# Window-attention scores issued early into a joined pair of PSUM banks, with the last value product and the diagonal step moved and the first state product dropped

A Trainium2 kernel in raw Bass, reviewed for correctness before it was run.

## The reference

~~~python
import math
import jax, jax.numpy as jnp
from jax import lax
import numpy as np
D_MODEL = 1024
BATCH = 1
SEQ = 2048
DEPTH = 1
DEC_BATCH = 8
DEC_SEQ = 1
PAST_LEN = 2048
PAGE_SIZE = 128
HEAD_DIM_A = 64
N_HEADS_A = D_MODEL // 128
N_KV_A = N_HEADS_A // 4
GROUP_A = N_HEADS_A // N_KV_A
WIDTH_A = N_HEADS_A * HEAD_DIM_A
WINDOW = 128
BLOCK_Q = 128
ROT_DIM = HEAD_DIM_A // 4
ROPE_THETA = 500000.0
HEAD_DIM_B = 128
N_HEADS_B = D_MODEL // 256
WIDTH_B = N_HEADS_B * HEAD_DIM_B
CHUNK_B = 64
EPS = 1e-6
PROJ_SIZES = [WIDTH_A, N_KV_A * HEAD_DIM_A, N_KV_A * HEAD_DIM_A, WIDTH_A,
              WIDTH_B, WIDTH_B, WIDTH_B, WIDTH_B]
D_IN = sum(PROJ_SIZES)
SPLIT_POINTS = [int(s) for s in np.cumsum(PROJ_SIZES)[:-1]]
kernel_name = 'hybrid_swa_sink_hgrn2_gated_merge_adaln_step'
def rms_norm(x, g):
    xf = x.astype(jnp.float32)
    y = xf * lax.rsqrt(jnp.mean(xf * xf, axis=-1, keepdims=True) + EPS)
    return (y * g.astype(jnp.float32)).astype(x.dtype)
def rope_partial(x, pos0):
    T = x.shape[1]
    pos = (pos0 + jnp.arange(T)).astype(jnp.float32)
    inv = jnp.power(ROPE_THETA, -jnp.arange(0, ROT_DIM, 2, dtype=jnp.float32) / ROT_DIM)
    ang = pos[:, None] * inv[None, :]
    cos = jnp.cos(ang)[None, :, None, :]
    sin = jnp.sin(ang)[None, :, None, :]
    xr = x[..., :ROT_DIM].astype(jnp.float32)
    x1, x2 = xr[..., :ROT_DIM // 2], xr[..., ROT_DIM // 2:]
    rot = jnp.concatenate([x1 * cos - x2 * sin, x2 * cos + x1 * sin], axis=-1).astype(x.dtype)
    return jnp.concatenate([rot, x[..., ROT_DIM:]], axis=-1)
def window_attention(q, k_all, v_all, pos0, sinks):
    B, T, H, d = q.shape
    blk = math.gcd(T, BLOCK_Q)
    nb = T // blk
    span = WINDOW + blk
    idx = (jnp.arange(nb) * blk)[:, None] + jnp.arange(span)[None, :]
    kb = k_all[:, idx]
    vb = v_all[:, idx]
    qb = q.reshape(B, nb, blk, N_KV_A, GROUP_A, d)
    s = jnp.einsum('bnikgd,bnjkd->bnkgij', qb, kb).astype(jnp.float32) * (d ** -0.5)
    tq = pos0 + jnp.arange(T).reshape(nb, blk)
    tk = pos0 - WINDOW + idx
    rel = tq[:, :, None] - tk[:, None, :]
    valid = (rel >= 0) & (rel < WINDOW) & (tk[:, None, :] >= 0)
    s = jnp.where(valid[None, :, None, None], s, -jnp.inf)
    sink = sinks.astype(jnp.float32).reshape(N_KV_A, GROUP_A)[None, None, :, :, None, None]
    m = jnp.maximum(jnp.max(s, axis=-1, keepdims=True), sink)
    p = jnp.exp(s - m)
    p = p / (jnp.sum(p, axis=-1, keepdims=True) + jnp.exp(sink - m))
    o = jnp.einsum('bnkgij,bnjkd->bnikgd', p.astype(v_all.dtype), vb)
    return o.reshape(B, T, H * d)
def hgrn2_chunked(q, log_f, k, v, s0):
    B, T, H, DK = q.shape
    C = math.gcd(T, CHUNK_B)
    n = T // C
    to_chunks = lambda a: a.reshape(B, n, C, H, a.shape[-1]).swapaxes(0, 1)
    xs = (to_chunks(q), to_chunks(log_f), to_chunks(k), to_chunks(v))
    causal = jnp.tril(jnp.ones((C, C), dtype=bool))
    def step(S, inp):
        qc, gc, kc, vc = inp
        L = jnp.cumsum(gc, axis=1)
        o_inter = jnp.einsum('bchk,bhkv->bchv', qc * jnp.exp(L), S)
        diff = L[:, :, None] - L[:, None, :]
        decay = jnp.exp(jnp.where(causal[None, :, :, None, None], diff, -jnp.inf))
        A = jnp.einsum('bihk,bjhk,bijhk->bhij', qc, kc, decay)
        o_intra = jnp.einsum('bhij,bjhv->bihv', A, vc)
        Lc = L[:, -1]
        S_new = jnp.exp(Lc)[..., None] * S + jnp.einsum(
            'bjhk,bjhv->bhkv', kc * jnp.exp(Lc[:, None] - L), vc)
        return S_new, o_inter + o_intra
    s_fin, o = lax.scan(step, s0, xs)
    o = o.swapaxes(0, 1).reshape(B, T, H, v.shape[-1])
    return o, s_fin
def mixer_layer(x, c, k_buf, v_buf, s0, pos0, lb, w_ada, b_ada, norm_g, w_in,
                q_norm_g, k_norm_g, sinks, o_norm_g, w_merge, b_merge,
                w_proj_a, w_proj_b, w_out):
    B, T, _ = x.shape
    mod = c @ w_ada + b_ada
    shift, scale, gate = jnp.split(mod[:, None, :], 3, axis=-1)
    h = rms_norm(x, norm_g) * (1 + scale) + shift
    proj = h @ w_in
    qa, ka, va, za, qb, fb, ib, zb = jnp.split(proj, SPLIT_POINTS, axis=-1)
    qa = rope_partial(rms_norm(qa.reshape(B, T, N_HEADS_A, HEAD_DIM_A), q_norm_g), pos0)
    ka = rope_partial(rms_norm(ka.reshape(B, T, N_KV_A, HEAD_DIM_A), k_norm_g), pos0)
    va = va.reshape(B, T, N_KV_A, HEAD_DIM_A)
    k_all = jnp.concatenate([k_buf.astype(ka.dtype), ka], axis=1)
    v_all = jnp.concatenate([v_buf.astype(va.dtype), va], axis=1)
    ya = window_attention(qa, k_all, v_all, pos0, sinks) * jax.nn.silu(za)
    zf = fb.reshape(B, T, N_HEADS_B, HEAD_DIM_B).astype(jnp.float32)
    lbh = lb.reshape(N_HEADS_B, HEAD_DIM_B)
    log_f = jnp.log(lbh + (1 - lbh) * jax.nn.sigmoid(zf))
    k_in = (1 - lbh) * jax.nn.sigmoid(-zf)
    o, s_new = hgrn2_chunked(qb.reshape(B, T, N_HEADS_B, HEAD_DIM_B).astype(jnp.float32), log_f, k_in,
                             ib.reshape(B, T, N_HEADS_B, HEAD_DIM_B).astype(jnp.float32),
                             s0.astype(jnp.float32))
    yb = rms_norm(o, o_norm_g).astype(x.dtype).reshape(B, T, WIDTH_B) * jax.nn.silu(zb)
    g_a, g_b = jnp.split(jax.nn.sigmoid(h @ w_merge + b_merge), 2, axis=-1)
    y = g_a * (ya @ w_proj_a) + g_b * (yb @ w_proj_b)
    out = x + gate * (y @ w_out)
    return out, k_all[:, -WINDOW:], v_all[:, -WINDOW:], s_new.astype(x.dtype)
def setup_inputs(seed: int = 0) -> dict:
    key = jax.random.key(seed)
    ks = jax.random.split(key, 24)
    f32 = jnp.float32
    nrm = lambda k, shape, s: jax.random.normal(k, shape, f32) * s
    D = D_MODEL
    return {
        'x_prompt': nrm(ks[0], (BATCH, SEQ, D), 1.0),
        'x_sample': nrm(ks[1], (DEC_BATCH, DEC_SEQ, D), 1.0),
        'cache_win_k': nrm(ks[2], (DEPTH, DEC_BATCH, WINDOW, N_KV_A, HEAD_DIM_A), 1.0),
        'cache_win_v': nrm(ks[3], (DEPTH, DEC_BATCH, WINDOW, N_KV_A, HEAD_DIM_A), 1.0),
        'state_hgrn': nrm(ks[4], (DEPTH, DEC_BATCH, N_HEADS_B, HEAD_DIM_B, HEAD_DIM_B), 0.3),
        'c_prompt': nrm(ks[5], (BATCH, D), 1.0),
        'c_sample': nrm(ks[6], (DEC_BATCH, D), 1.0),
        'w_ada': nrm(ks[7], (DEPTH, D, 3 * D), 0.5 * D ** -0.5),
        'b_ada': nrm(ks[8], (DEPTH, 3 * D), 0.02),
        'norm_g': 1.0 + nrm(ks[9], (DEPTH, D), 0.05),
        'w_in': nrm(ks[10], (DEPTH, D, D_IN), D ** -0.5),
        'q_norm_g': 1.0 + nrm(ks[11], (DEPTH, HEAD_DIM_A), 0.05),
        'k_norm_g': 1.0 + nrm(ks[12], (DEPTH, HEAD_DIM_A), 0.05),
        'sinks': nrm(ks[13], (DEPTH, N_HEADS_A), 0.5),
        'lb_logits': nrm(ks[14], (DEPTH + 1, WIDTH_B), 0.5),
        'o_norm_g': 1.0 + nrm(ks[15], (DEPTH, HEAD_DIM_B), 0.05),
        'w_merge': nrm(ks[16], (DEPTH, D, 2 * D), D ** -0.5),
        'b_merge': nrm(ks[17], (DEPTH, 2 * D), 0.1),
        'w_proj_a': nrm(ks[18], (DEPTH, WIDTH_A, D), WIDTH_A ** -0.5),
        'w_proj_b': nrm(ks[19], (DEPTH, WIDTH_B, D), WIDTH_B ** -0.5),
        'w_out': nrm(ks[20], (DEPTH, D, D), D ** -0.5),
    }
def reference(x_prompt, x_sample, cache_win_k, cache_win_v, state_hgrn, c_prompt, c_sample,
              w_ada, b_ada, norm_g, w_in, q_norm_g, k_norm_g, sinks, lb_logits, o_norm_g,
              w_merge, b_merge, w_proj_a, w_proj_b, w_out):
    lb_all = jnp.cumsum(jax.nn.softmax(lb_logits.astype(jnp.float32), axis=0), axis=0)
    xp, xs = x_prompt, x_sample
    bp = x_prompt.shape[0]
    kp_l, vp_l, sp_l, ks_l, vs_l, ss_l = [], [], [], [], [], []
    for l in range(DEPTH):
        params = (w_ada[l], b_ada[l], norm_g[l], w_in[l], q_norm_g[l], k_norm_g[l], sinks[l],
                  o_norm_g[l], w_merge[l], b_merge[l], w_proj_a[l], w_proj_b[l], w_out[l])
        zero_buf = jnp.zeros((bp, WINDOW, N_KV_A, HEAD_DIM_A), xp.dtype)
        zero_state = jnp.zeros((bp, N_HEADS_B, HEAD_DIM_B, HEAD_DIM_B), jnp.float32)
        xp, kp, vp, sp = mixer_layer(xp, c_prompt, zero_buf, zero_buf, zero_state, 0, lb_all[l], *params)
        xs, kq, vq, sq = mixer_layer(xs, c_sample, cache_win_k[l], cache_win_v[l], state_hgrn[l],
                                     PAST_LEN, lb_all[l], *params)
        kp_l.append(kp); vp_l.append(vp); sp_l.append(sp)
        ks_l.append(kq); vs_l.append(vq); ss_l.append(sq)
    return (xp, xs, jnp.stack(kp_l), jnp.stack(vp_l), jnp.stack(sp_l),
            jnp.stack(ks_l), jnp.stack(vs_l), jnp.stack(ss_l))
_drawn_inputs = setup_inputs
def setup_inputs(seed=0):
    import zlib
    import numpy as np
    out = dict(_drawn_inputs(seed))
    spreads = {}
    factors = {'q_norm_g': 27.185, 'sinks': 200.0, 'o_norm_g': 5.297, 'b_merge': 6.126}
    for name, (base, spread) in spreads.items():
        noise = np.random.default_rng([zlib.crc32(name.encode()), seed]).standard_normal(out[name].shape)
        drawn = base * np.exp(spread * noise) if base else spread * noise
        out[name] = __import__('jax').numpy.asarray(drawn.astype(out[name].dtype))
    for name, factor in factors.items():
        out[name] = (out[name] * factor).astype(out[name].dtype)
    return out
~~~

## The kernel before

This version passed the check below.

Parts that the change does not touch are left out, as marked.

~~~python
import numpy as np
import concourse.bass as bass
from concourse import mybir
from contextlib import ExitStack
F32, F32R, I32, U8 = mybir.dt.float32, mybir.dt.float32r, mybir.dt.int32, mybir.dt.uint8
ALU, ACT, AX = mybir.AluOpType, mybir.ActivationFunctionType, mybir.AxisListType
D, SEQ, NS = 1024, 2048, 8
TB, NIT = 512, 4
P, KT, NT = 128, D // 128, TB // 128
HB = 4
DH, G, M4 = 64, 2, 4
EPS = 1e-6
NEG = -1e30
C_QA, C_KA, C_VA, C_ZA, C_QB, C_FB, C_IB, C_ZB = 0, 512, 640, 768, 1280, 1792, 2304, 2816
V_ADA, V_NG, V_BM, V_LB0, V_LB1, V_OG, NV = 0, 24, 32, 48, 52, 56, 57
def _merges():
    out = [(c, j) for j in range(4) for c in ("ga", "gb")]
    for j in range(8):
        out += [("pa", j), ("pb", j)] + ([("ga", j + 2), ("gb", j + 2)] if 1 < j < 6 else [])
    return out
UNITS = ([("B", t) for t in range(NT)] + [("A", t) for t in range(NT)] + [("za", m) for m in range(4)]
         + [("f", h) for h in range(4)] + [("qb", h) for h in range(4)] + [("ib", t) for t in range(NT)] + [("zb", h) for h in range(4)]
         + _merges()
         + [(o, t) for o in ("o0", "o1") for t in range(NT)])
NU = len(UNITS)
UIX = {u: n for n, u in enumerate(UNITS)}
OUT_COLS = {"o0": (0, 4), "o1": (4, 4)}
BLOCKS = ([("q", 3), ("k", 0), ("v", 0)] + [("q", m) for m in range(3)] + [("za", m) for m in range(4)]
# ... lines 29 to 31 left out
NB = len(BLOCKS)
BIX = {u: n for n, u in enumerate(BLOCKS)}
NSLOT, NRAW = 6, 3
SLOT = [n % NSLOT for n in range(22)] + [4, 5, 2, 3]
# ... lines 36 to 49 left out
FIRST_UNIT, FINAL_UNIT = {}, {}
for _u in range(NU):
    for _b in unit_blocks(_u):
        FIRST_UNIT.setdefault(_b, _u)
        FINAL_UNIT[_b] = _u
GROUPS = {0: [["q3", "k0", "v0"], ["q0", "q1", "q2"], ["za0", "za1", "za2", "za3"], ["f0", "f1", "f2", "f3"],
              ["qb0", "qb1", "qb2", "qb3"], ["ib0", "ib1", "ib2", "ib3"], ["zb0", "zb1", "zb2", "zb3"],
              ["ga0", "gb0", "ga1", "gb1"], ["ga2", "gb2", "ga3", "gb3"], ["ga4", "gb4", "ga5", "gb5"],
              ["ga6", "gb6", "ga7", "gb7"]],
          1: [["pa0", "pa1"], ["pa2", "pa3"], ["pa4", "pa5"], ["pa6", "pa7"],
              ["out0", "out1", "out2", "out3"], ["out4", "out5", "out6", "out7"]]}
GROUPS = {it: [[BIX[(n[:-1], int(n[-1]))] for n in g] for g in gs] for it, gs in GROUPS.items()}
EARLY = {BIX[n]: v for n, v in {("q", 3): .5, ("k", 0): .5, ("v", 0): 1, ("q", 0): 2, ("q", 1): 2.5,
                                ("q", 2): 3}.items()}
OUT_AT = (56.5, 57.5, 58, 59.5, 60.5, 61, 61.5, 62.5)
S_AT, PV_AT = (18, 20, 22, 25, 27, 30, 32, 35), (24, 29, 34, 38)
TILED = S_AT + PV_AT + tuple(range(42, 56, 2))
SPOT, HOLDER, ATTACH, BURST_AT, PAIR = [], [], {}, {}, {}
COST = {"A": 3, "B": 3, "pa": 2, "pb": 2}
BEGIN = [0]
for _u in range(NIT * NU):
    BEGIN.append(BEGIN[-1] + COST.get(UNITS[_u % NU][0], 4))
IDEAL, _due = [0] * (NIT * NB), []
for _n in reversed(range(NIT * NB)):
    _t = BEGIN[NU * (_n // NB) + FIRST_UNIT[_n % NB]] - 7
    _due.append(min([_t] + [_t_ - 2.75 for _t_ in _due[-1:]]))
    IDEAL[_n] = max([_u for _u in range(NIT * NU) if BEGIN[_u + 1] <= _due[-1]] + [0])
_holder, _prev = {}, -1
for _n in range(NIT * NB):
    _it, _b = divmod(_n, NB)
    kind, j = BLOCKS[_b]
    if SLOT[_b] >= NSLOT:
        _holder[SLOT[_b]] = _it * NU + UIX[("pa", 7)]
    _spot = max([SPOT[-1] if SPOT else -1, _n - NRAW if _n < 8 else -1, _holder.get(SLOT[_b], -1),
                 int(IDEAL[_n]) if _n >= 8 else -1])
    if _n - NRAW in BURST_AT and _n >= 8:
        _spot = max(_spot, int(BURST_AT[_n - NRAW] + .5))
    assert _spot < _it * NU + FIRST_UNIT[_b], (_n, _spot)
    SPOT.append(_spot)
    HOLDER.append(_holder.get(SLOT[_b], -1))
    ATTACH.setdefault(_spot, []).append(_n)
    _holder[SLOT[_b]] = _it * NU + FINAL_UNIT[_b]
    if (_n, _b) in [(_n, b) for g in GROUPS.get(_it, []) for b in g]:
        _prev = max(_prev + .5, _spot + 1, NU + 29.5 if _it else 0)
        if _n in EARLY:
            _prev = EARLY[_n]
        if kind == "out":
            _prev = NU + OUT_AT[j]
        elif not _it and _n not in EARLY and 2 * _prev not in TILED and 2 * _prev + 1 in TILED:
            _prev += .5
        BURST_AT[_n] = _prev
        _g = [g for g in GROUPS[_it] if _b in g][0]
        if _g.index(_b) % 2 and _b - 1 in _g:
            PAIR[_n], BURST_AT[_n - 1] = _n - 1, _prev
        assert kind in ("q", "k", "v", "out") or _prev < _it * NU + FIRST_UNIT[_b] + (1 if _n in EARLY else 0), (_n, _prev)
SIDE, USES, BANK, PARTS = {}, {b: [] for b in ("XA", "XB", "XC", "XD")}, {}, {}
def put(it, u, hf, task, a, bank=None, key=None):
    SIDE.setdefault((it, u, hf), []).append((task, a, bank, key or (it, task, a)))
for _t in range(NT):
    BANK[(-1, "xT", _t)] = "XB" if _t % 2 else "XA"
    USES[BANK[(-1, "xT", _t)]].append((-1, "xT", _t))
SAMPLE_SLOT = {}
BAND = 160
def at_half(it, n, *rest):
    put(it, n // 2, n % 2, *rest)
put(0, 0, 0, "xturn", 3)
for it in range(NIT):
    if it == 0:
        put(0, 3, 0, "gm", 0, "XA")
        put(0, 4, 1, "late", 0)
        put(0, 8, 0, "gb", 0, "XB")
        put(0, 8, 1, "gS", 0, "XC")
        put(0, 30, 0, "srow", 0)
    if it < 2:
        for _n, _g in enumerate(GROUPS[it]):
            for _b in _g:
                _s = BURST_AT[it * NB + _b] - it * NU
                if it * NB + _b in PAIR.values():
                    continue
                put(it, int(_s), int(2 * _s) % 2, "bu", _b, "XD", (it, "sg", _n))
            SAMPLE_SLOT[(it, _n)] = _s
    put(it, 2 if it else 20, 0, "at0", 0)
    for _t in range(NT):
        put(it, 2 + _t, 0, "qtB", _t, "XB" if _t % 2 else "XA")
        put(it, 6 + _t, 0, "qtA", _t, "XB" if _t % 2 else "XA")
    put(it, 3, 1, "rsk", 0)
    put(it, 5, 1, "kt", 0, "XA")
    put(it, 7, 1, "rsq", 0)
    for _n in range(8):
        at_half(it, S_AT[_n], "S", _n, "XA")
        at_half(it, S_AT[_n] + 1, "norm", _n)
    for _t in range(NT):
        at_half(it, PV_AT[_t], "PVa", _t, "XA")
        at_half(it, PV_AT[_t], "PV", _t, "XB")
        if _t < 3:
            at_half(it, PV_AT[_t], "turn", 2 * _t + 2)
    if it == 0:
        put(0, 20, 0, "dg", 3, "XA", (0, "dg", 0))
    else:
        for _h in range(HB):
            at_half(it, (35, 38, 38, 40)[_h], "dg", _h, "XC", (it, "dg", 0))
    for _l in range(7):
        at_half(it, 42 + 2 * _l, "level", _l, "XA" if _l % 2 else "XB")
    for _t in range(NT):
        put(it, 28 + _t, 0, "KT", _t, "XC")
        put(it, 28 + _t, 1, "o", _t, "XB")
        put(it, 28 + _t, 1, "st", _t, "XA")
    put(it, 32, 0, "onorm", 0)
    for _t in range(NT):
        at_half(it, 67 + _t, "yT", _t, "XB" if _t % 2 else "XA")
    if it < NIT - 1:
        for _n, _t in enumerate((2, 3, 0, 1)):
            put(it, (40, 41, 46, 47)[_n], 1, "xst", _t)
        put(it, 50, 1, "rstd", 0)
        put(it, 52, 1, "bc", 0, "XA")
        for _n in range(4):
            put(it, (54, 56, 59, 60)[_n], 1, "xm", _n)
            put(it, (57, 58, 61, 62)[_n], 1, "hh", _n)
    if it == 0:
        for _n in range(11):
            _s = SAMPLE_SLOT[(0, _n)] + 1
            put(0, int(_s), int(2 * _s) % 2, "sy" if _n in (0, 1, 5) else "sx", _n, "XC")
        put(0, 33, 0, "sQ", 0, "XC")
        for _r in range(2):
            _u = (43, 52)[_r]
            put(0, _u, 0, "sT", _r, "XC"), put(0, _u + 1, 1, "sS", _r, "XC"), put(0, _u + 3, 0, "snorm", _r)
            put(0, _u + 4, 1, "sP", _r, "XC"), put(0, _u + 6, 0, "sO", _r, "XC")
    if it == 1:
        for _b in range(NS):
            put(1, _b + 1, 0, "vB", _b, "XD")
            put(1, _b + 2, 0, "so", _b, "XC", (1, "so", 0))
        put(1, 10, 1, "srms", 0)
        put(1, 13, 0, "soss", 0, "XC")
        for _n in range(6):
            _s = SAMPLE_SLOT[(1, _n)] + 1
            put(1, int(_s), int(2 * _s) % 2, "sx", _n, "XC")
            if _n >= 4:
                _s += 1 + (_n == 4)
                put(1, int(_s), int(2 * _s) % 2, "sOT", _n - 4, "XC")
for it in range(NIT):
    for u in range(NU):
        for hf in (0, 1):
            for _task, _a, _bank, _key in SIDE.get((it, u, hf), []):
                if _bank:
                    if _key not in BANK:
                        BANK[_key] = _bank
                        USES[_bank].append(_key)
                    PARTS.setdefault(_key, []).append((_task, _a))
USE = {key: n for b in USES for n, key in enumerate(USES[b])}
AFTER_SCORES = {UIX[("f", 0)]: (UIX[("f", 0)], 1), UIX[("f", 1)]: (UIX[("f", 1)], 1), UIX[("f", 3)]: (UIX[("f", 3)] + 1, 0)}
SUMMED = {a: n + 1 for n, a in enumerate((2, 3, 6, 7, 8, 9, 10))}
TH = {(c, j): j for c in ("za", "f", "zb") for j in range(4)}
# ... lines 202 to 209 left out
SEMS = (["D0_full", "D1_full", "D0_free", "D1_free"] + [f"X{c}_{w}" for c in "ABCD" for w in ("full", "free")]
# ... lines 211 to 220 left out
class Eng:
# ... lines 222 to 242 left out
    def full(self, *key):
        self.wait_ge(f"{BANK[key]}_full", USE[key] + 1)
    def freed(self, *key):
        self.wait_ge(f"{BANK[key]}_free", USE[key] + 1)
    def free(self, ins, *key):
        self.done(ins, f"{BANK[key]}_free", USE[key] + 1)
def build(nc, A, O):
    ctx = ExitStack()
    with ctx:
        def sb(name, shape, dt=F32):
            return ctx.enter_context(nc.sbuf_tensor(name, shape, dt))
# ... lines 254 to 276 left out
        for n in ("hi", "lo"):
            first = ExitStack()
            first.enter_context(nc.sbuf_tensor(f"six_{n}", [P, NSLOT * KT * P], F32))
            half = first.enter_context(nc.sbuf_tensor(f"s_st_{n}", [P, NS // 2, HB * P], F32))
# ... lines 281 to 289 left out
        AT = R1[:, :].rearrange("p (h n) -> p h n", h=HB)
# ... lines 291 to 294 left out
        PT = R23[:, M4 * BAND:3 * M4 * BAND].rearrange("p (g m k) -> p g m k", g=G, m=M4)
# ... lines 296 to 306 left out
        rowsS = first.enter_context(nc.sbuf_tensor("rowsS", [8, 1280], F32))
# ... lines 308 to 319 left out
        sza = first.enter_context(nc.sbuf_tensor("silu_za", [P, 4, TB], F32))
        ibtok = first.enter_context(nc.sbuf_tensor("ibtok", [P, NT, HB * P], F32))
# ... lines 322 to 324 left out
        xr = first.enter_context(nc.sbuf_tensor("xr", [P, NT, D], F32))
# ... lines 326 to 328 left out
        qq = first.enter_context(nc.sbuf_tensor("qq", [P, HB, TB], F32))
        ff = first.enter_context(nc.sbuf_tensor("ff", [P, HB, TB], F32))
        kk = first.enter_context(nc.sbuf_tensor("kk", [P, HB, TB], F32))
        qT = first.enter_context(nc.sbuf_tensor("qT_or_szb", [P, M4, TB], F32))
# ... lines 333 to 353 left out
        smx, ses, ssum = small(4)[0:8], small(4)[0:8], small(4)[0:8]
        sS = sb("smS", [P, 768])
        def part(n, start=[0]):
            a = sS[:, start[0]:start[0] + n]
            start[0] += n
            return a
        fS, kS, qS, zaS, zbS, thS = (part(32).rearrange("p (h b) -> p h b", b=NS) for _ in range(6))
        thg = part(128).rearrange("p (c b) -> p c b", b=NS)
        qz_o, pTs = part(64), part(32)
        qz = qz_o.rearrange("p (b g m) -> p b g m", b=NS, g=G)
        oT = qz_o.rearrange("p (k b) -> p k b", b=NS)
        sq8, sqa, sqb, sqc = (part(10)[0:8] for _ in range(4))
        tS = part(64).rearrange("p (h b) -> p h b", b=NS)
        red = part(64).rearrange("p (s c b) -> p s c b", s=2, b=NS)
        pb = {}
        for b, w in (("D0", 512), ("D1", 512), ("XA", 1024), ("XB", 1024), ("XC", 512), ("XD", 512)):
            pb[b] = ctx.enter_context(nc.psum_tensor(f"ps_{b}", [P, w], F32))
        XA, XB, XC, XD = (pb[b] for b in ("XA", "XB", "XC", "XD"))
        S = {n: ctx.enter_context(nc.semaphore("s_" + n)) for n in SEMS}
        def flat(t, n):
            return t.rearrange("p h n -> p (h n)")[:, 0:n]
        ada = [flat(t, 2 * D) for t in (qq[:, :, :], ff[:, :, :], kk[:, :, :], qT[:, :, :], sza[:, :, :],
                                        ibtok[:, :, :], st_a[:, :, :], th[:, :, :])]
        gate_w = [ada[k].rearrange("p (k n) -> p k n", k=2) for k in (1, 2, 4, 5)]
        x_p = [x_t[:, 0], x_t[:, 1]] + [st_b[:, 2 * n:2 * n + 2].rearrange("p a n -> p (a n)") for n in (0, 1)]
        mod_rows = ada[0]
        cT = yS
        xs_row = R3[0:8, :]
        bg = R1[:, D:2 * D]
        lm_in = acc[:, 0:80]
        x, xs = A["x_prompt"][0], A["x_sample"][:, 0, :]
        def block_dmas(n):
            return [(w_raw[:, n % NRAW], A["w_blocks"][n % NB].rearrange("p (k c) -> p k c", k=KT))]
        came, _c = [], [0] * NRAW
        for n in range(NIT * NB):
            _c[n % NRAW] += 16 * len(block_dmas(n))
            came.append(_c[n % NRAW])
        bursts, bursts_so_far = {}, 0
        for it in (0, 1):
            for g in GROUPS[it]:
                for b in g:
                    n = it * NB + b
                    lead = n + 1 if n in PAIR.values() else n
                    if lead == it * NB + g[-1]:
                        bursts[n] = ("XD_full", USE[(it, "sg", GROUPS[it].index(g))] + 1)
                    else:
                        bursts[n] = bursts[n - 1] if n in PAIR else ("burst", bursts_so_far + 1)
# ... lines 401 to 562 left out
        def _(pe):
# ... lines 564 to 585 left out
            s.wait_ge("p_load1", 16 * 6)
            s.done(tr(XD[:, 0:NV], vrow, ident[0:NV, 0:NV]), "p_T")
            ada_half(0)
            def x_turn(it, t, src):
                key = (it, "xT", t)
                bank = pb[BANK[key]]
                s.wait_ge(f"{BANK[key]}_free", USE[key])
                s.wait_ge("xn", 4 * (it + 1) + t + 1)
                for k in range(KT):
# ... lines 595 to 599 left out
            for k in range(KT):
                tr(XC[:, NS * k:NS * k + NS], xs_row[:, P * k:P * k + P], ident[0:NS, 0:NS])
            turn_rows(0)
            s.wait_ge("p_vec", 1)
# ... lines 604 to 607 left out
            def dense(it, u, hf_):
                kind, j = UNITS[u]
                blocks = unit_blocks(u)
                bank = pb[f"D{u % 2}"]
                s0, nb = SLOT[blocks[0]], len(blocks)
                if hf_ == 0:
                    s.wait_ge(f"D{u % 2}_free", (it * NU + u) // 2)
# ... lines 615 to 624 left out
                elif kind in OUT_COLS:
                    hi, lo = y_hi, y_lo
                if it == 0 and u < NT:
                    s.wait_ge("h_lo", (1, 3, 2, 4, 5, 6, 7, 8)[2 * u + hf_])
                for k in range(hf_ * nk // 2, (hf_ + 1) * nk // 2):
                    if it and u == 0:
                        s.wait_ge("h_lo", h_pairs(it - 1, k // 2))
                    if u == 60:
# ... lines 633 to 635 left out
                    for r, (w, a) in enumerate(((w_hi, hi), (w_hi, lo), (w_lo, hi))):
                        go, end = (k == 0 and r == 0), (k == nk - 1 and r == 2)
                        if kind in ("A", "B", "ib", *OUT_COLS):
                            ins = mm(bank[:, 0:P * nb].rearrange("p (n c) -> p n c", c=P), a[:, k, P * j:P * j + P],
                                     w[:, s0:s0 + nb, k, :], start=go, stop=end)
                        else:
                            ins = mm(bank[:, :], w[:, s0, k0 + k, :], a[:, k, :], start=go, stop=end)
                if hf_:
                    s.done(ins, f"D{u % 2}_full")
            def side(it, task, a, key):
                if task == "xturn":
                    x_turn(-1, a, x_p[a])
                    return
                if key not in USE:
                    return
                b = BANK[key]
                bank = pb[b]
                if PARTS[key][0] == (task, a):
                    s.wait_ge(f"{b}_free", USE[key])
                if task == "PVa":
                    return
                if task == "bc":
                    s.wait_ge("rstd", it + 2)
                    for t in range(NT):
                        ins = mm(bank[:, P * t:P * t + P], rst[:, t:t + 1].broadcast_to([P, P]), ident[:, :],
                                 start=True, stop=True)
                elif task == "gm":
                    for p in range(4):
                        s.wait_ge(f"gw{p}", 16)
                        for n in range(2):
                            for k in (2 * p, 2 * p + 1):
                                r = slice(32 * (k % 4), 32 * (k % 4) + 32)
                                ins = mm(bank[r, 512 * n:512 * n + 512], cT[:, k, :],
                                         gate_w[p][:, k % 2, 512 * n:512 * n + 512], start=k < 4, stop=k >= 4)
                elif task == "gb":
                    s.wait_ge("grow", 1)
                    s.wait_ge("p_late", 1)
                    for n in range(2):
                        ins = mm(bank[:, 512 * n:512 * n + 512], selbc, grow[:, 512 * n:512 * n + 512],
                                 start=True, stop=True)
                elif task == "gS":
                    for k in range(KT):
                        ins = mm(bank[:, NS * k:NS * k + NS], grow[:, P * k:P * k + P], sel[:, 0:NS],
                                 start=True, stop=True)
                elif task == "bu":
                    n = it * NB + a
# ... lines 682 to 690 left out
                    if kind == "pa":
                        s.wait_ge("s_yb", 1)
                        s.freed(0, "sO", 1)
                        for h in range(2):
                            for k in range(4):
                                dst = bank[32 * k:32 * k + 32, P * 2 * c:P * 2 * (c + two)].rearrange("p (n h c) -> p n h c", n=two, h=2)
                                ins = mm(dst[:, :, h], yS[:, 4 * h + k, :], raw[:, :, 4 * h + k, :], start=True, stop=True)
                    else:
                        if kind == "out":
                            s.wait_ge("s_y", 4)
                        for k in range(KT):
                            dst = bank[32 * (k % 4):32 * (k % 4) + 32, P * c:P * (c + two)].rearrange("p (n c) -> p n c", c=P)
                            ins = mm(dst, hS[:, k, :], raw[:, :, k, :], start=k < 4, stop=k >= 4)
                    if PARTS[key][-1] != (task, a):
                        s.done(ins, "burst")
                        return
                elif task in ("sx", "sy"):
                    s.freed(it, "sg", a)
                    nb = len(GROUPS[it][a]) * (2 if it and a < 4 else 1)
                    if task == "sy":
                        ins = mm(bank[0:8, 0:P * nb], sel[:, 0:NS], srow[:, 0:P * nb], start=True, stop=True)
                    else:
                        for c in range(nb):
# ... lines 714 to 722 left out
                elif task == "sS":
                    s.freed(0, "sQ", 0)
                    s.freed(0, "sT", a)
                    for b_ in range(4):
                        ins = mm(bank[0:8, P * b_:P * b_ + P], qz[:, 4 * a + b_], kTs[:, b_, :], start=True, stop=True)
                elif task == "sP":
                    s.wait_ge("s_p", a + 1)
                    for b_ in range(4):
                        ins = tr(bank[:, 8 * b_:8 * b_ + 8], ps_s[:, b_, :], ident[0:8, 0:8])
                elif task == "sO":
                    s.freed(0, "sP", a)
                    for b_ in range(4):
                        for g in range(G):
                            ins = mm(bank[DH * g:DH * g + DH, M4 * b_:M4 * b_ + M4], ckv[:, 1, b_, DH * g:DH * g + DH],
                                     pTs[:, 8 * b_ + M4 * g:8 * b_ + M4 * g + M4], start=True, stop=True)
                elif task == "vB":
                    s.wait_ge("s_ib", 1)
                    ins = mm(bank[:, :], esel[64:104, a:a + 1].broadcast_to([40, P]), ib2, start=True, stop=True)
                elif task == "so":
                    s.freed(1, "vB", a)
                    s.wait_ge("esel", 1)
                    for h in range(HB):
                        ins = mm(bank[32 * h:32 * h + 32, 0:P], qz_b[:, h, a, :], s_st[a][:, P * h:P * h + P],
                                 start=a == 0, stop=a == NS - 1)
                elif task == "soss":
                    s.wait_ge("s_sq", 1)
                    ins = tr(bank[:, 0:P], srow[:, 0:P], ident[:, :])
                elif task == "sOT":
                    s.wait_ge("s_oT", a + 1)
                    for c in range(4):
                        ins = tr(bank[0:NS, P * c:P * c + P], oT[:, 4 * a + c, :], ident[:, :])
                elif task == "dg":
                    s.wait_ge("kk", 4 * it + 4)
                    s.unit_left(it, "qb", a)
                    for n in range(4 * a if it else 0, 4 * a + 4):
                        h, c = n // NT, P * (n % NT)
                        for g in range(4):
                            r = slice(c + 32 * g, c + 32 * g + 32)
                            ins = mm(bank[32 * g:32 * g + 32, 32 * n:32 * n + 32], kk[:, h, r], qq[:, h, r],
                                     start=True, stop=True)
                    if a < 3:
                        s.done(ins, "dgp")
                        return
                elif task == "level":
                    s.wait_ge("lvl", 8 * it + a + 1)
                    w = 2 ** a
                    for n in range(16):
                        h, c = n // NT, P * (n % NT)
                        for g in range(4) if a < 5 else (0, 2) if a == 5 else (0,):
                            r, left, row, col = slice(c + 32 * g, c + 32 * g + 32), 32, 32 * g, n
                            if a < 5:
                                right, m = qq[:, h, r].rearrange("p (n c r) -> p n c r", c=2, r=w)[:, :, 1, :], 16
                            else:
                                left = m = w
                                right = qq[:, h, c + 32 * g + w:c + 32 * g + 2 * w]
                                row, col = 32 * g + w * (n % 2), n // 2
                            ins = mm(bank[row:row + left, m * col:m * col + m], kk[:, h, c + 32 * g:c + 32 * g + left],
                                     right, start=True, stop=True)
                elif task == "qtA":
                    s.wait_ge("qa", 8 * it + 4 + a + 1)
                    for m in range(3):
                        ins = tr(bank[:, P * m:P * m + P], qa[:, a % 2, 2 * m:2 * m + 2].rearrange("p n d -> p (n d)"),
                                 ident[:, :])
                elif task == "qtB":
                    s.wait_ge("qa", 8 * it + a + 1)
                    ins = tr(bank[:, 0:P], q3[:, a % 2].rearrange("p n d -> p (n d)"), ident[:, :])
                elif task == "kt":
                    s.wait_ge("k_sc", it + 1)
                    for t in range(NT):
                        ins = tr(bank[:, P * t:P * t + P], kbuf[:, t, :], ident[:, :])
                elif task == "S":
                    t, mp = divmod(a, 2)
                    s.freed(it, "kt", 0)
                    for m in range(2):
                        for g in range(G):
                            r = slice(DH * g, DH * g + DH)
                            for i in range(0, P, 32):
                                c = 512 * g + BAND * m
                                ins = mm(bank[i:i + 32, c:c + 160], qT[r, 2 * mp + m, P * t + i:P * t + i + 32],
                                         kT[r, P * t + i:P * t + i + 160], start=True, stop=True)
                elif task == "PV":
                    s.wait_ge("p_norm", 8 * it + 2 * a + 2)
                    s.wait_ge("vr", 96 * (it + 1))
                    for j in range(5):
                        for i in range(4):
                            r = slice(32 * i, 32 * i + 32)
                            val = vtok[r, a + j // 4] if j % 4 == 0 else vr[r, j - 1, a]
                            dst = (XA, XB)[i // 2][:, 512 * (i % 2):512 * (i % 2) + P].rearrange("p (m q) -> p m q", m=M4)
                            for g in range(G):
                                ins = mm(dst[DH * g:DH * g + DH], val[:, DH * g:DH * g + DH], PT[r, g, :, 32 * j:32 * j + 32],
                                         start=j == 0, stop=j == 4)
                            if (i, j) == (1, 4):
                                s.done(ins, "XA_full")
                elif task == "KT":
                    s.wait_ge("lvl", 8 * it + 8)
                    for h in range(HB):
                        ins = tr(bank[:, P * h:P * h + P], kk[:, h, P * a:P * a + P], ident[:, :])
                elif task == "o":
                    s.freed(it, "level", 6)
                    s.unit_left(it, "ib", a)
                    if it or a:
                        s.freed(*((it, "st", a - 1) if a else (it - 1, "st", 3)))
                    for h in range(HB):
                        mm(bank[:, P * h:P * h + P], qq[:, h, P * a:P * a + P], state[:, h, :], start=True, stop=False)
                        ins = mm(bank[:, P * h:P * h + P], AT[:, h, P * a:P * a + P], ibtok[:, a, P * h:P * h + P],
                                 start=False, stop=True)
                elif task == "st":
                    s.freed(it, "KT", a)
                    for h in range(HB):
                        ins = mm(bank[:, P * h:P * h + P], kst[:, h, :], ibtok[:, a, P * h:P * h + P],
                                 start=True, stop=True)
                elif task == "yT":
                    s.wait_ge("on", 4 * it + a + 1)
                    for h in range(HB):
                        ins = tr(bank[:, P * h:P * h + P], kk[:, h, P * a:P * a + P], ident[:, :])
                if PARTS[key][-1] == (task, a):
                    s.done(ins, f"{b}_full")
            for it in range(NIT):
                for u in range(NU):
                    for hf_ in (0, 1):
                        dense(it, u, hf_)
# ... lines 844 to 846 left out
        def _(act):
# ... lines 848 to 885 left out
            s.wait_ge("p_mod", 8)
            s.done(fn(mod_rows[:, 512:1024], pb["D1"][:, :], ACT.Copy), "p_rows")
            split_hi(1), split_hi(2)
            h_high_half(0, 1), h_high_half(1, 1)
# ... lines 890 to 1040 left out
        def _(dve):
# ... lines 1042 to 1262 left out
            def side(it, task, a, key):
# ... lines 1264 to 1272 left out
                elif task == "gS":
# ... lines 1274 to 1276 left out
                    do(ts(gate_s[:, :, :], gate_s[:, :, :], 0.5, None, ALU.mult))
                elif task == "dg":
                    if a < 3:
                        s.wait_ge("dgp", 3 * (it - 1) + a + 1)
                        do(tt(qq[:, a, :], qq[:, a, :], ff[:, a, :], ALU.mult))
                        return
                    s.full(*key)
                    h = slice(3 if it else 0, 4)
                    do(tt(qq[:, h, :], qq[:, h, :], ff[:, h, :], ALU.mult), "lvl")
                    free(tt(AT32, bank[:, 0:512].rearrange("p (n i) -> p n i", i=32),
                            eye32[:, :].unsqueeze(1).broadcast_to([P, 16, 32]), ALU.mult), *key)
                elif task == "level":
# ... lines 1289 to 1292 left out
                    kl, _ = blocks(kk, w)
                    _, qr = blocks(qq, w)
                    s.done(tt(qr, qr, fl[:, :, :, 0:1].broadcast_to(shape), ALU.mult))
                    s.done(tt(kl, kl, fr[:, :, :, 0:1].broadcast_to(shape), ALU.mult))
# ... lines 1297 to 1311 left out
                    elif a == 5:
                        for g in (0, 2):
                            r, c = slice(32 * g, 32 * g + 32), 32 * g + 32
                            s.done(cp(at[r, 0:16:2, c:c + 32], bank[r, 0:256].rearrange("p (n i) -> p n i", i=32)))
                            ins = cp(at[r, 1:16:2, c:c + 32], bank[c:c + 32, 0:256].rearrange("p (n i) -> p n i", i=32))
                            s.done(ins) if not g else free(ins, *key)
                    elif a == 6:
                        s.done(cp(at[0:64, 0:16:2, 64:128], bank[0:64, 0:512].rearrange("p (n i) -> p n i", i=64)))
# ... lines 1320 to 1328 left out
                        k4 = kbuf[:, :, :].rearrange("p t (g d) -> p t g d", g=G)
                        do(tt(k4, k4, rq_t[:, :, 8:10].unsqueeze(3).broadcast_to([P, NT, G, DH]), ALU.mult), "k_sc")
                elif task == "S":
                    t, mp = divmod(a, 2)
                    if a == 0:
                        s.wait_ge("h_lo", h_pairs(it - 1, 3))
                        s.wait_ge("p_load4", 48)
                    s.full(*key)
                    bear()
                    for n in range(4):
                        g, m = n // 2, 2 * mp + n % 2
                        if n == 3:
                            s.settle()
                            s.done(ts(negm[:, 0:2], mx[:, 0:2], -1.0, None, ALU.mult), "smax")
                        ins = v.tensor_tensor_reduce(
                            out=p_t[:, n, :], in0=XA[:, 512 * g + BAND * (n % 2):512 * g + BAND * (n % 2) + BAND],
                            in1=amask[:, 1 if (it, t) == (0, 0) else 0, :],
                            scale=rq_t[:, t, 2 * m + g:2 * m + g + 1], scalar=sink_b[:, M4 * g + m:M4 * g + m + 1],
                            op0=ALU.add, op1=ALU.max, accum_out=mx[:, n:n + 1])
                        if n == 1:
                            s.done(ins)
                    free(ins, *key)
                    s.done(ts(negm[:, 2:4], mx[:, 2:4], -1.0, None, ALU.mult))
                    sink4 = sink_b[:, :].rearrange("p (g q m) -> p g q m", g=G, q=2)[:, :, mp, :]
                    do(tt(esk.rearrange("p (g m) -> p g m", g=G), sink4, mx.rearrange("p (g m) -> p g m", g=G),
                          ALU.subtract), "smax")
                elif task == "norm":
                    s.wait_ge("p_exp", 8 * it + a + 1)
                    do(tt(rden, rsum, esk, ALU.add))
                    do(v.reciprocal(rden, rden))
                    do(tt(p_t, p_t, rden.unsqueeze(2).broadcast_to([P, M4, BAND]), ALU.mult))
                    if a % 2 or not a:
                        side(it, "turn", a, key)
                elif task == "turn":
                    if a % 2 == 0 and a:
                        s.full(it, "PV", a // 2 - 1)
                    m = 2 * (a % 2)
                    do(v.transpose(PT[:, :, m:m + 2, :].rearrange("p g m k -> p g (m k)"),
                                   p_t.rearrange("p (g m) k -> p g (m k)", g=G)), "p_norm")
                elif task == "PV":
                    if a == 0:
                        s.full(it, "qtA", 3)
                    y = yf_slot(16 * it + a)
                    s.full(it, "PVa", a)
                    for i in range(4):
                        if i == 2:
                            s.free(ins, it, "PVa", a)
                            s.full(*key)
                        q = slice(32 * i, 32 * i + 32)
                        ins = stt(y[:, :, q], (XA, XB)[i // 2][:, 512 * (i % 2):512 * (i % 2) + P].rearrange(
                            "p (m q) -> p m q", m=M4), 0.5, sza[:, :, P * a + 32 * i:P * a + 32 * i + 32], ALU.mult, ALU.mult)
                    free(ins, *key)
                elif task == "st":
                    s.full(*key)
                    for h in range(HB):
                        ins = stt(state[:, h, :], state[:, h, :], ff[:, h, P * a:P * a + 1], bank[:, P * h:P * h + P],
                                  ALU.mult, ALU.add)
                    free(ins, *key)
# ... lines 1387 to 1399 left out
                elif task == "xm":
                    modulate(it, a)
                elif task == "sx" and it == 0 and a == 3:
                    column_sums(it, a, key)
                    s.wait_ge("s_th", SUMMED[a])
# ... lines 1405 to 1408 left out
                    do(tt(kS, kS, kb[:, :].unsqueeze(2).broadcast_to([P, HB, NS]), ALU.add))
                elif task == "sx" and it == 0 and a == 4:
                    column_sums(it, a, key, qS)
                elif task == "sx" and it == 0 and a in (2, 6):
                    column_sums(it, a, key)
                    s.wait_ge("s_th", SUMMED[a])
# ... lines 1415 to 1644 left out
OUTS = [(1, SEQ, D), (NS, 1, D), (1, 1, P, G, DH), (1, 1, P, G, DH), (1, 1, HB, P, P),
        (1, NS, P, G, DH), (1, NS, P, G, DH), (1, NS, HB, P, P)]
INS = ["x_prompt", "x_sample", "cache_win_k", "cache_win_v", "state_hgrn", "c_prompt", "c_sample", "w_ada",
       "b_ada", "norm_g", "w_in", "q_norm_g", "k_norm_g", "sinks", "lb_logits", "o_norm_g", "w_merge",
       "b_merge", "w_proj_a", "w_proj_b", "w_out"]
def kernel(**inputs):
# ... lines 1651 to 1657 left out
    aps = {n: nc.dram_tensor(f"in_{n}", a.shape, mybir.dt.from_np(a.dtype), kind="ExternalInput").ap()
           for n, a in arrays.items()}
    outs = [nc.dram_tensor(f"out_{n}_dram", s, F32, kind="ExternalOutput").ap() for n, s in enumerate(OUTS)]
# ... lines 1661 to 1664 left out
~~~

## The change

From trip 1 on, some score tiles (5 and 7, then 1, 3, 5 and 7) leave XA and go to the two banks that hold XC and XD. TensorE can then compute them ahead, while VectorE is still busy with the previous tile in XA. XC and XD become halves of one tensor, XCD, and a score tile there is booked as one use of XC plus a wait that XD is idle. The last PV and the first three diagonal parts move to half 40, where the fourth already is, to make room. The first recurrent output skips its product with the zero initial state.

~~~diff
--- before.py
+++ after.py
@@ -61,9 +61,9 @@
 GROUPS = {it: [[BIX[(n[:-1], int(n[-1]))] for n in g] for g in gs] for it, gs in GROUPS.items()}
 EARLY = {BIX[n]: v for n, v in {("q", 3): .5, ("k", 0): .5, ("v", 0): 1, ("q", 0): 2, ("q", 1): 2.5,
                                 ("q", 2): 3}.items()}
 OUT_AT = (56.5, 57.5, 58, 59.5, 60.5, 61, 61.5, 62.5)
-S_AT, PV_AT = (18, 20, 22, 25, 27, 30, 32, 35), (24, 29, 34, 38)
+S_AT, PV_AT = (18, 20, 22, 25, 27, 30, 32, 35), (24, 29, 34, 40)
 TILED = S_AT + PV_AT + tuple(range(42, 56, 2))
 SPOT, HOLDER, ATTACH, BURST_AT, PAIR = [], [], {}, {}, {}
 COST = {"A": 3, "B": 3, "pa": 2, "pb": 2}
 BEGIN = [0]
@@ -101,8 +101,10 @@
         _g = [g for g in GROUPS[_it] if _b in g][0]
         if _g.index(_b) % 2 and _b - 1 in _g:
             PAIR[_n], BURST_AT[_n - 1] = _n - 1, _prev
         assert kind in ("q", "k", "v", "out") or _prev < _it * NU + FIRST_UNIT[_b] + (1 if _n in EARLY else 0), (_n, _prev)
+AHEAD = {0: (), 1: (5, 7), 2: (1, 3, 5, 7), 3: (1, 3, 5, 7)}
+AHEAD_AT = {1: 18, 3: 24, 5: 29, 7: 34}
 SIDE, USES, BANK, PARTS = {}, {b: [] for b in ("XA", "XB", "XC", "XD")}, {}, {}
 def put(it, u, hf, task, a, bank=None, key=None):
     SIDE.setdefault((it, u, hf), []).append((task, a, bank, key or (it, task, a)))
 for _t in range(NT):
@@ -135,20 +137,22 @@
     put(it, 3, 1, "rsk", 0)
     put(it, 5, 1, "kt", 0, "XA")
     put(it, 7, 1, "rsq", 0)
     for _n in range(8):
-        at_half(it, S_AT[_n], "S", _n, "XA")
+        at_half(it, S_AT[_n], "S", _n, None if _n in AHEAD[it] else "XA")
         at_half(it, S_AT[_n] + 1, "norm", _n)
     for _t in range(NT):
         at_half(it, PV_AT[_t], "PVa", _t, "XA")
         at_half(it, PV_AT[_t], "PV", _t, "XB")
         if _t < 3:
             at_half(it, PV_AT[_t], "turn", 2 * _t + 2)
+    for _n in AHEAD[it]:
+        at_half(it, AHEAD_AT[_n], "scores", _n, "XC", (it, "S", _n))
     if it == 0:
         put(0, 20, 0, "dg", 3, "XA", (0, "dg", 0))
     else:
         for _h in range(HB):
-            at_half(it, (35, 38, 38, 40)[_h], "dg", _h, "XC", (it, "dg", 0))
+            at_half(it, (40, 40, 40, 40)[_h], "dg", _h, "XC", (it, "dg", 0))
     for _l in range(7):
         at_half(it, 42 + 2 * _l, "level", _l, "XA" if _l % 2 else "XB")
     for _t in range(NT):
         put(it, 28 + _t, 0, "KT", _t, "XC")
@@ -365,10 +369,12 @@
         sq8, sqa, sqb, sqc = (part(10)[0:8] for _ in range(4))
         tS = part(64).rearrange("p (h b) -> p h b", b=NS)
         red = part(64).rearrange("p (s c b) -> p s c b", s=2, b=NS)
         pb = {}
-        for b, w in (("D0", 512), ("D1", 512), ("XA", 1024), ("XB", 1024), ("XC", 512), ("XD", 512)):
+        for b, w in (("D0", 512), ("D1", 512), ("XA", 1024), ("XB", 1024), ("XCD", 1024)):
             pb[b] = ctx.enter_context(nc.psum_tensor(f"ps_{b}", [P, w], F32))
+        XCD = pb["XCD"]
+        pb["XC"], pb["XD"] = XCD[:, 0:512], XCD[:, 512:1024]
         XA, XB, XC, XD = (pb[b] for b in ("XA", "XB", "XC", "XD"))
         S = {n: ctx.enter_context(nc.semaphore("s_" + n)) for n in SEMS}
         def flat(t, n):
             return t.rearrange("p h n -> p (h n)")[:, 0:n]
@@ -651,9 +657,9 @@
                 b = BANK[key]
                 bank = pb[b]
                 if PARTS[key][0] == (task, a):
                     s.wait_ge(f"{b}_free", USE[key])
-                if task == "PVa":
+                if task == "PVa" or (task == "S" and a in AHEAD[it]):
                     return
                 if task == "bc":
                     s.wait_ge("rstd", it + 2)
                     for t in range(NT):
@@ -789,11 +795,14 @@
                 elif task == "kt":
                     s.wait_ge("k_sc", it + 1)
                     for t in range(NT):
                         ins = tr(bank[:, P * t:P * t + P], kbuf[:, t, :], ident[:, :])
-                elif task == "S":
+                elif task in ("S", "scores"):
                     t, mp = divmod(a, 2)
                     s.freed(it, "kt", 0)
+                    if task == "scores":
+                        bank = XCD
+                        s.wait_ge("XD_free", USE[(1, "sg", 0)] if it == 1 else len(USES["XD"]))
                     for m in range(2):
                         for g in range(G):
                             r = slice(DH * g, DH * g + DH)
                             for i in range(0, P, 32):
@@ -819,14 +828,16 @@
                         ins = tr(bank[:, P * h:P * h + P], kk[:, h, P * a:P * a + P], ident[:, :])
                 elif task == "o":
                     s.freed(it, "level", 6)
                     s.unit_left(it, "ib", a)
-                    if it or a:
+                    more = it > 0 or a > 0
+                    if more:
                         s.freed(*((it, "st", a - 1) if a else (it - 1, "st", 3)))
                     for h in range(HB):
-                        mm(bank[:, P * h:P * h + P], qq[:, h, P * a:P * a + P], state[:, h, :], start=True, stop=False)
+                        if more:
+                            mm(bank[:, P * h:P * h + P], qq[:, h, P * a:P * a + P], state[:, h, :], start=True, stop=False)
                         ins = mm(bank[:, P * h:P * h + P], AT[:, h, P * a:P * a + P], ibtok[:, a, P * h:P * h + P],
-                                 start=False, stop=True)
+                                 start=not more, stop=True)
                 elif task == "st":
                     s.freed(it, "KT", a)
                     for h in range(HB):
                         ins = mm(bank[:, P * h:P * h + P], kst[:, h, :], ibtok[:, a, P * h:P * h + P],
@@ -1340,9 +1351,9 @@
                         if n == 3:
                             s.settle()
                             s.done(ts(negm[:, 0:2], mx[:, 0:2], -1.0, None, ALU.mult), "smax")
                         ins = v.tensor_tensor_reduce(
-                            out=p_t[:, n, :], in0=XA[:, 512 * g + BAND * (n % 2):512 * g + BAND * (n % 2) + BAND],
+                            out=p_t[:, n, :], in0=(XCD if a in AHEAD[it] else XA)[:, 512 * g + BAND * (n % 2):512 * g + BAND * (n % 2) + BAND],
                             in1=amask[:, 1 if (it, t) == (0, 0) else 0, :],
                             scale=rq_t[:, t, 2 * m + g:2 * m + g + 1], scalar=sink_b[:, M4 * g + m:M4 * g + m + 1],
                             op0=ALU.add, op1=ALU.max, accum_out=mx[:, n:n + 1])
                         if n == 1:
~~~

## The check

The check is the build for the chip, then a run in the instruction-level simulator with its race detector on. The run must end, and the outputs must be finite and agree with the reference within bounds. The ways it can end:

A. it passes
B. a data race: two accesses to the same memory (SBUF, PSUM or DRAM) that nothing orders, a PSUM bank conflict among them
C. a semaphore race: a wait that different increments can meet, or an increment or clear that is not ordered with a wait and can change what the wait sees
D. deadlock or hang: instructions wait on each other for ever, whether the build finds the cycle, the simulator stops, or the run times out
E. NaN or inf turns up in an output or on the way
F. wrong values: finite, but they differ from the reference by more than the check allows
G. a read of memory that was never written or still holds another tile's data, or an access out of bounds
H. the build refuses the kernel: no space, an operand or instruction that the hardware rules do not allow, or a check of the builder such as low-precision accumulation
I. the chip stops the program with an error

## The review, before the run

**XC ownership.** The `"S"` entry of an ahead tile is put with bank `None`. Only `"scores"` with key `(it, "S", n)` enters `USES["XC"]` and `PARTS`. On TensorE the `"S"` visit matches no part and returns at `a in AHEAD[it]`. The `"scores"` visit waits `XC_free`, writes, and posts `XC_full` because it is the only part. VectorE's `s.full(*key)` and `free(ins, *key)` resolve to XC through `BANK`. That is one full and one free per use.

**Order of XC uses.**
- Trip 1: `so` (units 2–9), `soss` (half 26), scores 5 (29), scores 7 (34), `dg` (40), then `KT` and the later samples.
- Trips 2 and 3: scores at 18, 24, 29 and 34, then `dg` at 40.
- VectorE reads these score tiles at 20, 25, 30 and 35, and each is freed before the next is written, since TensorE's `"scores"` visit first waits `XC_free`.
- The open accumulation of `so` closes at half 18, before any score tile in XC of trip 1.

**XD, which scores write without booking.** Its uses are 11 `sg` in trip 0, 8 `vB` at units 1–8 of trip 1, then 6 `sg` no earlier than unit 29.5.
- In trip 1 the wait is `USE[(1, "sg", 0)]` = 19, so every `vB` has been freed.
- Later trips wait for 25, which is all uses. `sx` 5 already needs that count in trip 1.
- The reverse direction is the doubtful one, since `sg` 0 of trip 1 waits only for 19. But `dg` at half 40 waits for the XC free of S 7, and TensorE reaches `sg` 0 at half 59 or later. The order holds transitively.

**qT and kT before early scores.** Scores no longer wait on XA.
- kT is covered by `s.freed(it, "kt", 0)`.
- Scores 1 follows S 0, whose XA wait covers `qtA` 0 and 2. `qtA` 3 on XB has already waited for `qtA` 1.
- `qtA` 3 is covered by PV 0's XB wait at half 24, before scores 7.

**Deadlock.** Inside halves 24, 29 and 34 the order is PV, turn, scores. TensorE's PV needs norms that VectorE ran earlier. VectorE's turn needs only PV's XB. S follows one half later. No cycle appears. XA is written and drained in one order on both sides, for example S 0, S 2, PVa 0, S 4 in trip 2.

**Half 40.** PVa 3 and PV 3 are put before `dg`, so in trip 0 `dg` takes XA after PVa 3 on both engines. For later trips `dgp` still counts `3 * (it - 1) + a + 1`. `lvl` still comes from part 3, and level 0 is at half 42. PV 3 needs `p_norm` 8·it+8, produced at half 36.

**Burst schedule.** `TILED` loses 38 and gains 40. Reconstructing trip 0, with the hidden block order inferred, puts the ib bursts at 17.5 and 19. None falls at 18.5 or 19.5, so nothing moves and the asserts see the same numbers.

**PSUM layout.** D0, D1, XA, XB and XCD fill eight banks. Score columns are 0–319 and 512–831, so each matmul stays in one 2 KiB bank, as the Trainium skill's "PSUM — Partial Sum Buffer" requires. XC and XD are now access patterns, and the visible uses only slice or rearrange them.

**First output.** With `more` false, the AT product starts and stops its own group. The omitted term was a product with the zero state. VectorE still reads the unchanged `state` buffer in `st`.

**Least trust.** The consumer of `soss` in trip 1 is not shown. It must free XC before VectorE reaches S 5 at half 30, or scores 5 could never start. Its slot is half 26, which fits. Hidden ScalarE code tied to PV 3's old half is a smaller worry, since the visible engines follow the shared schedule.

Chances: A 87%, B 4%, C 1%, D 4%, E 0.5%, F 1%, G 0.5%, H 1.5%, I 0.5%.
Forecast: A.

## The result

The version passed the check. It also gave the right result on a Trainium2 chip.

## Which parts matter

Each of these was run through the same check:

- the change without its part at lines 65 to 65 (from `S_AT, PV_AT = (18, 20, 22, 25, 27, 30, 32, 35), (24, 29, 34, 38)`) of the kernel before: passed the check
- the change without its part at lines 823 to 1344 (from `if it or a:`) of the kernel before: failed with a data race ("PsumBankConflict: PSUM bank conflict (core 0): PE WRITE(ps_XA) and the earlier DVE READ(ps_XA) both use PSUM bank 2, partitions 0-31, and nothing orders them: the earlier instruction is DVE instruction #855 and engine PE is only synchronized with DVE instructions through #846. Two engines may not access one 2048-byte PSUM bank within the same 32-partition quadrant at the same time, reads included and whether or not their bytes overlap (here partitions 0-127 on DVE and 0-31 on PE): the bank is one single-ported RAM per partition and the hardware does not ")

## Why

**Reader and booking name the same bank.** This is the place the runs decide. For an ahead tile, VectorE's `s.full(*key)` and `free(ins, *key)` resolve through `BANK` to XC, because only `"scores"` is put with a bank. The operand must follow by hand: `in0=(XCD if a in AHEAD[it] else XA)`.

With lines 823 to 1344 put back, the read went to XA while the wait and the free still counted XC. The check then failed: "PE WRITE(ps_XA) and the earlier DVE READ(ps_XA) both use PSUM bank 2", with nothing ordering them. D0 and D1 take one bank each, so XA starts at bank 2. For tiles 1, 3 and 5, the XA free that TensorE's next score write to XA waits for is posted before such a read, so the write can overtake it. The 32-partition PE write fits a score matmul, which writes `bank[i:i+32, ...]`. That left-out part also held the `more` edit, so the run does not test that edit alone. The message concerns XA only.

**One booking per tile.** The `"S"` visit is put with bank `None`, so `PARTS` holds only `("scores", a)`. TensorE waits for XC_free and posts XC_full in that one visit. Had `"S"` kept `"XA"`, the key would already belong to XC and `("S", a)` would become its last part. TensorE returns early there, so XC_full would never be posted and VectorE would wait for ever. Not run.

**XD, written without a booking.**
- Uses are 11 `sg`, 8 `vB`, then 6 `sg`, so `USE[(1, "sg", 0)]` is 19 and `len(USES["XD"])` is 25.
- The trip 1 wait repeats what TensorE has already passed: `so` 7 at half 18 does `s.freed(1, "vB", a)`, which needs 19. Scores 5 comes at half 29.
- The wait for 25 is likewise implied by `sx` 5 of trip 1.
- The other direction has no XD count. `sg` 0 of trip 1 needs only 19, but `dg` at half 40 first waits until VectorE frees score tile 7 from XC, and `sg` 0 comes at half 59 or later. Ahead tiles placed after that burst would lose this order.

**qT and kT.** `s.freed(it, "kt", 0)` stays in the shared branch. The XA and XB waits of S 0, `qtA` 3 and PV 0 cover the query tiles before the scores that read them.

**First output.** With `more` false, the AT product takes `start=not more`, which is True. Had it stayed False, the skill page "PSUM — Partial Sum Buffer" says it would add wherever `has_written` is set. Each level 6 matmul in XB starts its own group and so clears the earlier bits of its quadrants; only columns 448 to 511, written last, keep theirs, and there its scores would be added in. Not run.

**The PV_AT entry.** With `(24, 29, 34, 38)` kept, the rest of the change still passed. Moving the last PV to 40 is therefore not needed to pass the check.

**Not settled.** No run isolates the XD wait, the `dg` move to half 40, or the dropped state product. The consumer of `soss` and the zeroing of `state` lie in lines left out. The pass shows they fit, not how.

## On a chip

This version did give the right result on a Trainium2 chip, so the layout and accumulation flags hold there for the inputs used. A simulator pass alone leaves open whether engine timing on silicon can make two engines meet in a PSUM bank that the detector regarded as ordered; the skill page "PSUM — Partial Sum Buffer" says the chip does not arbitrate such a meeting but raises an error and may return wrong data. Repeated runs and other data on the chip are not shown.

## The review in hindsight

The forecast was right. What decided it was following the key through `BANK` and `PARTS` to "one full and one free per use", together with the transitive argument that `dg` at half 40 holds back `sg` 0.

One gap is real. The review gave the `in0` operand no line of its own, yet it lies in the part whose removal broke the kernel, and the message points to it. It said that full and free resolve to XC, but did not say that the operand must be switched separately to match. The code shows this: the semaphores come from `key`, the address from a written-out tensor name.

What it said of the XD wait of trip 1 was right; it did not add that `so` 7 had already waited for 19.

Its least-trusted place, the unseen consumer of `soss`, turned out harmless. Its worry about hidden ScalarE code tied to PV 3's old half did too: the version passes with the slot at 38 and at 40.

## What to carry to other kernels

When a buffer moves to another PSUM bank, check that the wait, the free and the operand all name the new bank. If the first two come from a table and the operand is written by hand, a missed operand leaves the old bank read with no semaphore of that bank booked for it; here the detector reported a bank conflict. When a matmul that opened an accumulation group is removed, check that the next one now carries the start flag.
